# A change to a kernel

A Trainium2 kernel in Tile. Each change is traced through the code before it is run; then its result is given, and at the end why.

## The inputs

From the reference program:

~~~python
D_MODEL = 1024
BATCH = 1
SEQ = 512
DEPTH = 2
HEAD_DIM = 64
A_GROUPS = ((128, 1), (512, 4), (2048, 16))
A_HEADS_PER_GROUP = 4
A_HEADS = A_HEADS_PER_GROUP * len(A_GROUPS)
A_WIDTH = A_HEADS * HEAD_DIM
B_HEADS = D_MODEL // HEAD_DIM
B_WIDTH = B_HEADS * HEAD_DIM
N_A = DEPTH // 2
N_B = DEPTH - N_A
D_FF = 2816
CONV_W = 3
ROPE_DIM = HEAD_DIM // 4
ROPE_THETA = 500000.0
BLK = 128
EPS = 1e-6
NEG = -1e30
kernel_name = "yoco_dilated_fox_convffn_trunk"
_drawn_inputs = setup_inputs
def setup_inputs(seed: int = 0) -> dict:
    key = jax.random.key(seed)
    ks = jax.random.split(key, 14)
    def nrm(k, shape, fan_in):
        return jax.random.normal(k, shape, jnp.float32) * fan_in ** -0.5
    return {
        "x": jax.random.normal(ks[0], (BATCH, SEQ, D_MODEL), jnp.float32),
        "norm_gains": 1.0 + 0.05 * jax.random.normal(ks[1], (DEPTH, 4, D_MODEL), jnp.float32),
        "w_qkv_a": nrm(ks[2], (N_A, D_MODEL, 3 * A_WIDTH), D_MODEL),
        "w_o_a": nrm(ks[3], (N_A, A_WIDTH, D_MODEL), A_WIDTH),
        "w_q_b": nrm(ks[4], (N_B, D_MODEL, B_WIDTH), D_MODEL),
        "w_o_b": nrm(ks[5], (N_B, B_WIDTH, D_MODEL), B_WIDTH),
        "kv_norm": 1.0 + 0.05 * jax.random.normal(ks[6], (D_MODEL,), jnp.float32),
        "w_kvf": nrm(ks[7], (D_MODEL, 2 * B_WIDTH + B_HEADS), D_MODEL),
        "b_f": 3.0 + 0.5 * jax.random.normal(ks[8], (B_HEADS,), jnp.float32),
        "w_up": nrm(ks[9], (DEPTH, D_MODEL, 2 * D_FF), D_MODEL),
        "conv_w": nrm(ks[10], (DEPTH, CONV_W, 2 * D_FF), CONV_W),
        "conv_b": 0.01 * jax.random.normal(ks[11], (DEPTH, 2 * D_FF), jnp.float32),
        "w_down": nrm(ks[12], (DEPTH, D_FF, D_MODEL), D_FF),
    }
def setup_inputs(seed=0):
    import zlib
    import numpy as np
    out = dict(_drawn_inputs(seed))
    spreads = {}
    factors = {'conv_b': 4.734}
    for name, (base, spread) in spreads.items():
        noise = np.random.default_rng([zlib.crc32(name.encode()), seed]).standard_normal(out[name].shape)
        drawn = base * np.exp(spread * noise) if base else spread * noise
        out[name] = __import__('jax').numpy.asarray(drawn.astype(out[name].dtype))
    for name, factor in factors.items():
        out[name] = (out[name] * factor).astype(out[name].dtype)
    return out
~~~

## The kernel

This version passes the check below. Parts that the changes do not touch are left out, as marked.

~~~python
import itertools
from contextlib import ExitStack
import concourse.bass as bass
import concourse.tile as tile
from concourse import mybir
from concourse.masks import make_identity
from concourse._compat import with_exitstack
F32 = mybir.dt.float32
F32R = mybir.dt.float32r
BF16 = mybir.dt.bfloat16
AF = mybir.ActivationFunctionType
ALU = mybir.AluOpType
D = 1024
T = 512
NB = 4
KD = D // 128
HD = 64
DFF = 2816
NF = DFF // 128
# ... lines 20 to 26 stand in the diff
LAST = 3
FILL = 26
class Weights:
    def __init__(self, nc, new_raw, new_pair, pieces):
        self.nc, self.new_raw, self.new_pair, self.pieces = nc, new_raw, new_pair, pieces
        self.ahead, self.ahead_dma = 4, 2
        self.raw, self.ready, self.half_done = {}, {}, []
        self.kept, self.added = {}, set()
        self.n_dma = self.n_split = self.n_get = 0
    def load(self, n):
        while self.n_dma < min(n, len(self.pieces)):
            raw = self.new_raw(self.n_dma)
            for dst, src in self.pieces[self.n_dma](raw):
                self.nc.sync.dma_start(dst, src)
            self.raw[self.n_dma] = raw
            self.n_dma += 1
    def high(self, minus=False):
        if self.n_split < len(self.pieces):
            self.load(self.n_split + 1 + self.ahead_dma)
            raw, pair = self.raw.pop(self.n_split), self.new_pair()
            for s in HALVES[self.n_split < 2]:
                self.nc.scalar.copy(pair[:, 0, s], raw[:, s])
            if minus:
                self.nc.scalar.activation(pair[:, 1], raw, AF.Copy, scale=-1.0)
            self.half_done.append((raw, pair))
    def low(self):
        if self.half_done:
            raw, pair = self.half_done.pop()
            for s in HALVES[self.n_split < 2]:
                self.nc.vector.tensor_tensor(pair[:, 1, s], raw[:, s], pair[:, 0, s].bitcast(F32), ALU.subtract)
            if self.n_split in self.kept:
                self.kept[self.n_split] = raw
            self.ready[self.n_split] = (pair[:, 0], pair[:, 1])
            self.n_split += 1
    def take(self, k):
        self.load(self.n_split + k + self.ahead_dma)
        raws = [self.raw.pop(self.n_split + i) for i in range(k)]
        self.n_split += k
        return raws
    def low_added(self):
        if self.half_done:
            raw, pair = self.half_done.pop()
# ... lines 69 to 71 left out
    def high_added(self):
        self.high(True)
        self.low_added()
    def split(self, n):
        while self.n_split < min(n, len(self.pieces)):
            if self.n_split in self.added:
                self.high_added()
                continue
            self.high()
            self.low()
    def get(self):
        self.n_get += 1
        self.split(self.n_get + self.ahead - 1)
        return self.ready.pop(self.n_get - 1)
@with_exitstack
def trunk_kernel(ctx, tc, x, norm_gains, w_qkv_a, w_o_a, w_q_b, w_o_b, kv_norm, w_kvf, b_f,
                 w_up, conv_w, conv_b, w_down, rope, out):
    nc = tc.nc
    act, dve, pool, pe, sp = nc.scalar, nc.vector, nc.gpsimd, nc.tensor, nc.sync
# ... lines 91 to 96 left out
    def t8(shape, dt=F32, name="t8"):
        return p8.tile(shape, dt, tag="t8", name=name)
    def t4(shape, dt=F32, name="t4"):
        return p4.tile(shape, dt, tag="t4", name=name)
# ... lines 101 to 139 left out
    dT = [tc.dram_tile([ND, 128, 2048], F32, name=f"dT{l}") for l in range(2)]
    def add_ffn(l):
        starts.append(len(pieces))
        for c in range(NF):
            if c in SEVEN:
# ... lines 145 to 149 left out
        for j in range(ND):
# ... lines 151 to 153 left out
        add_rows(w_down[l], range(1, NF, 2))
# ... lines 155 to 176 left out
    def new_raw(n):
        if n >= 6:
            return t4([128, 1024], name="wraw")
        if n % 2 == 0:
            early.append(t8([128, 2, 1024], name="wearly"))
        return early[-1][:, n % 2]
    W = Weights(nc, new_raw, lambda: t8([128, 2, 1024], F32R, name="w"), pieces)
    W.kept = {v0: None, v0 + 1: None}
    W.added = {n + i for n in starts for i in range(2 * SEVEN[0])}
    ctx.enter_context(tc.manual_schedule())
    h = cst.tile([128, NB, D], F32, name="h")
    H2 = (slice(0, 512), slice(512, 1024))
    def load_x(b, i):
        sp.dma_start(h[:, b, H2[i]], xv[b * 128:(b + 1) * 128, H2[i]])
    def load_gain(src, name):
        t = t4([128, D], name=name)
        sp.dma_start(t, bass.AP(tensor=src.tensor, offset=src.offset, ap=[[0, 128], [1, D]]))
# ... lines 194 to 204 left out
    sp.dma_start(g_rows, norm_gains[0, 0].rearrange("(k p) -> k p", p=128))
# ... lines 206 to 215 left out
    rp = t4([128, 8, 32], name="rope")
    sp.dma_start(rp, rope)
# ... lines 218 to 232 left out
    def mm3(o, ah, al, bh, bl, first, last, shared=False):
        pe.matmul(o, ah, bh, start=first, stop=False, skip_group_check=shared)
        pe.matmul(o, ah, bl, start=False, stop=False, skip_group_check=shared)
        pe.matmul(o, al, bh, start=False, stop=last, skip_group_check=shared)
    def rstd_h(b, r=None):
# ... lines 238 to 242 left out
        r = small(1, "rs") if r is None else r
        dve.reciprocal(r, sd)
        return r
    def normed(b, r, gain):
        xn = t4([128, D], name="xn")
        for s, g in zip(H2, gain):
            dve.scalar_tensor_tensor(xn[:, s], h[:, b, s], r, g, ALU.mult, ALU.mult)
        return xn
    def by_half(gain):
        return [gain[:, s] for s in H2]
    class Mix:
        def __init__(self, gain):
            self.gain, self.st = gain, {}
        def half(self, b, n, hf, o):
            self.part(b, n, o, H2[hf], n == 1)
        def part(self, b, n, o, s, last):
            if n == 0:
                self.st[b] = (small(2, "ss"), t4([128, D], name="mix"), small(1, "sd"), small(1, "vr"))
# ... lines 261 to 265 left out
            elif n == 0:
# ... lines 267 to 270 left out
        def add(self, b, parts=(slice(0, D),), done=None):
            _, m, sd, _ = self.st.pop(b)
            r = small(1, "rs")
            dve.reciprocal(r, sd)
            for s in parts:
                dve.scalar_tensor_tensor(h[:, b, s], m[:, s], r, h[:, b, s], ALU.mult, ALU.add)
                if done is not None:
                    done(s)
    def new_xT(name):
        hi = [t8([128, 4, T], F32R, name=f"{name}h{i}") for i in range(2)]
        lo = [t8([128, 4, T], F32R, name=f"{name}l{i}") for i in range(2)]
        return hi, lo
    def transpose_in(b, xn, xT):
        pts = []
        for i in range(2):
            pt = bank([128, 4, 128], name="xt_ps")
            pts.append(pt)
            for k in range(4):
                pe.transpose(pt[:, k, :], xn[:, (4 * i + k) * 128:(4 * i + k + 1) * 128], ident)
            s = slice(b * 128, b * 128 + 128)
            hi, lo = xT[0][i], xT[1][i]
            act.copy(hi[:, :, s], pt)
            dve.tensor_tensor(lo[:, :, s], pt, hi[:, :, s].bitcast(F32), ALU.subtract)
        return pts
    def xs(xT, kc, s):
        return xT[0][kc // 4][:, kc % 4, s], xT[1][kc // 4][:, kc % 4, s]
    def feat_mm(w, xT, o, s):
        wh, wl = (t.rearrange("p (k c) -> p k c", k=8) for t in w)
        for kc in range(KD):
            bh, bl = xs(xT, kc, s)
            mm3(o[:, s], wh[:, kc, :], wl[:, kc, :], bh, bl, kc == 0, kc == KD - 1)
    ALL, LO, HI = slice(0, 512), slice(0, 256), slice(256, 512)
    class Proj:
# ... lines 304 to 310 left out
        def step(self, kc, b, hf):
            ah, al = self.get_act(kc)
            w = self.weight(kc)
            s = slice(b * 128, b * 128 + 128)
            if kc == 0:
                self.banks[b, hf] = bank([128, 512], name="acc")
            mm3(self.banks[b, hf], ah[:, s], al[:, s], w[0][:, H2[hf]], w[1][:, H2[hf]], kc == 0, kc == self.KC - 1)
        def both(self, kc, b):
            if (kc, b) not in self.done:
                self.done.add((kc, b))
                for hf in range(2):
                    self.step(kc, b, hf)
        def finish(self, bd, ahead, hook=None):
            n = self.KC - self.R
            if hook is None:
# ... lines 326 to 332 left out
                    if b == 2:
                        hook()
                    for kc in range(n):
                        self.both(kc, b)
            for b in range(NB):
                for hf in range(2):
                    for i in range(self.R):
                        if b == 0 and hf == 0:
                            W.ahead = ahead + self.R - i
                        self.step(n + i, b, hf)
                    bd.half(b, hf, hf, self.banks[b, hf])
            W.ahead = 4
    class Boundary:
        order = (0, 1, 2, 3)
# ... lines 347 to 354 stand in the diff
            if n == 0:
                if i >= 2:
# ... lines 357 to 362 stand in the diff
            self.r[b] = rstd_h(b)
            self.xn[b] = normed(b, self.r[b], by_half(self.gain_next))
        def transpose(self, b):
# ... lines 366 to 373 stand in the diff
                return
            if b == 2:
                self.high = t8([128, 2, 4, 256], name="xsum")
            dve.tensor_tensor(self.high[:, 0, :, s], pts[0], self.low[:, 0, :, s], ALU.subtract)
            dve.tensor_tensor(self.high[:, 1, :, s], pts[1], self.high[:, 0, :, s], ALU.subtract)
        def sums(self):
            x, y = self.low, self.high
            dve.tensor_tensor(x[:, 0], x[:, 0], y[:, 1], ALU.subtract)
            dve.tensor_tensor(x[:, 1], x[:, 1], y[:, 1], ALU.subtract)
    class SharedBoundary(Boundary):
        order = (2, 3, 0, 1)
        def __init__(self, gain_mix, gains, name):
            super().__init__(gain_mix, None, name)
            self.gains = gains
        def half(self, i, n, hf, o):
            b = self.order[i]
            self.mix.half(b, n, hf, o)
            if (i, n) == (3, 0):
                self.transpose(self.order[1], lambda: self.norm(self.order[2]))
            elif n == 0 and i >= 1:
                self.norm(self.order[i - 1])
            if n == 1:
                self.mix.add(b)
            if (i, n) == (2, 1):
                self.transpose(self.order[0])
        def norm(self, b):
            self.r[b] = rstd_h(b)
            self.xn[b] = xn = t4([128, D], name="xn")
            dve.tensor_scalar(xn, h[:, b, :], self.r[b], None, ALU.mult)
        def transpose(self, b, later=None):
            if self.xT is None:
                self.xT = new_xT(self.name)
                self.nT = [t8([128, 4, T], name=f"nT{i}") for i in range(2)]
                self.kept = t8([128, 2, 2, 4, 128], name="xkept")
                self.xf = {}
            xn, s = self.xn.pop(b), slice(b * 128, b * 128 + 128)
            pts, xfs = [], []
            for i in range(2):
                pt = bank([128, 4, 128], name="xt_ps")
                for k in range(4):
                    pe.transpose(pt[:, k, :], xn[:, (4 * i + k) * 128:(4 * i + k + 1) * 128], ident)
                xf = self.kept[:, b - 2, i] if b >= 2 else t2([128, 4, 128], name="xf")
                dve.tensor_tensor(xf, pt, self.gains[:, 4 * i:4 * i + 4, None].to_broadcast([128, 4, 128]), ALU.mult)
                pts.append(pt)
                xfs.append(xf)
            for i, xf in enumerate(xfs):
                hi, lo = self.xT[0][i][:, :, s], self.xT[1][i][:, :, s]
                act.copy(hi, xf)
                dve.tensor_tensor(lo, xf, hi.bitcast(F32), ALU.subtract)
            if later is not None:
                later()
            for i, pt in enumerate(pts):
# ... lines 426 to 428 left out
        def sums(self, b):
# ... lines 430 to 438 left out
        def split_early(self, n):
            t = t8([128, 2, 4, 256], F32R, name="xs")
            for b in range(2):
                self.split_sum(t, self.xf[b][1 if n == 1 else 0], (slice(None), slice(None), slice(b * 128, b * 128 + 128)))
# ... lines 443 to 447 left out
        def split_late(self, i):
            t = t8([128, 2, 4, 256], F32R, name="xs")
# ... lines 450 to 454 left out
        def second(self, xT, kc):
            n, g = self.nT[kc // 4][:, kc % 4, :], self.gains[:, 8 + kc:9 + kc]
            hi, lo = xs(xT, kc, ALL)
            act.activation(hi, n, AF.Identity, scale=g)
            dve.scalar_tensor_tensor(lo, n, g, hi.bitcast(F32), ALU.mult, ALU.subtract)
    class Final:
        order = (2, 3, 0, 1)
# ... lines 462 to 464 left out
        def out(self, b):
            self.mix.add(b, H2, lambda s: sp.dma_start(outv[b * 128:(b + 1) * 128, s], h[:, b, s]))
        def half(self, i, n, hf, o):
            self.mix.half(self.order[i], n, hf, o)
            if n and i != 2:
                self.out(self.order[i])
        def part(self, b, n, o, s):
            self.mix.part(b, n, o, s, n == 2)
            if n != 1:
                self.out(b if n else self.order[2])
    def first_products(bd, n):
        bd.norm(3)
        outs = [bank([128, T], name="first") for _ in range(n)]
        ws = []
        for i, o in enumerate(outs):
            ws.append(W.get())
# ... lines 481 to 488 stand in the diff
    def load_conv(l):
        rows = t2([44, 4, 128], name="cv_rows")
        for j in range(3):
            sp.dma_start(rows[:, j, :], conv_w[l, j].rearrange("(c p) -> c p", p=128))
        sp.dma_start(rows[:, 3, :], conv_b[l].rearrange("(c p) -> c p", p=128))
        return rows
    def conv_columns(rows):
        pc = bank([128, 4, 44], name="cv_ps")
        for j in range(4):
            pe.transpose(pc[:, j, :], rows[:, j, :], ident[:44, :44])
        cp = sml.tile([128, 4, 44], F32, tag="conv", name="conv", bufs=2)
        dve.tensor_copy(cp, pc)
        return cp
    def down_sums(pairs, place, queue, lag, behind):
        live, n = [], len(pairs)
        for i in range(n + lag + behind):
            if i < n:
                l, j = pairs[i]
                a, b = place()
                live.append((a, b))
                r = w_down[l][j * 256:j * 256 + 256, :].rearrange("(c p) d -> c p d", p=128)
                sp.dma_start(a, r[0])
                sp.dma_start(b[:, 0:512], r[1, :, 512:1024])
                sp.dma_start(b[:, 512:1024], r[1, :, 0:512])
            if 0 <= i - lag < n:
                a, b = live[i - lag]
                dve.tensor_tensor(a[:, 0:512], a[:, 512:1024], a[:, 0:512], ALU.subtract)
                dve.tensor_tensor(a[:, 512:1024], b[:, 0:512], a[:, 512:1024], ALU.subtract)
                dve.tensor_tensor(b[:, 0:512], b[:, 0:512], a[:, 0:512], ALU.subtract)
                dve.tensor_tensor(b[:, 512:1024], b[:, 512:1024], b[:, 0:512], ALU.subtract)
            i -= lag + behind
            if i >= 0:
                l, j = pairs[i]
                for q, t in enumerate(live[i]):
                    queue[min(i, len(queue) - 1)].dma_start(dT[l][j, :, q * 1024:q * 1024 + 1024], t)
            yield
    def in_one():
        t = t8([128, 2, 1024], name="dsums")
        return t[:, 0], t[:, 1]
    def in_two():
        return [t4([128, 1024], name="dsums") for _ in range(2)]
    def ffn(l, bd, cp, nxt, ahead):
        hD = tc.dram_tile([NF, 128, T], F32, name="hD")
        sD = tc.dram_tile([ND, 128, 256], F32, name="sD")
# ... lines 533 to 539 left out
        def taps(c, banks, between=None):
            bb = t4([128, 2, T], name="bb")
            for i, ch in ((0, c), (1, NF + c)):
                first_tap(bb, i, banks[i], ch)
                other_taps(bb, i, banks[i], ch)
                if i == 0 and between is not None:
                    between()
            return bb
        gated = []
        def product():
            if gated:
                c, bb = gated.pop()
                hc[c] = t2([128, T], name="hc")
                pool.tensor_tensor(hc[c], bb[:, 0, :], bb[:, 1, :], ALU.mult)
                if c - 1 in hc:
                    pool.dma_start(hD[c - 1], hc.pop(c - 1))
        def glu(c, bb):
            act.activation(bb[:, 0, :], bb[:, 0, :], AF.Gelu_apprx_tanh)
            gated.append((c, bb))
        def post(c, banks, between=None, bb=None):
            product()
            if bb is None:
                bb = taps(c, banks, between)
            else:
                first_tap(bb, 0, banks[0], c)
                other_taps(bb, 0, banks[0], c)
            glu(c, bb)
        xT = None
        XA, XB = [], []
        def split_sums():
            src = {"T1": bd.high[:, 0], "T2": bd.high[:, 1], "T3": bd.low[:, 0], "T4": bd.low[:, 1]}
            bd.low = bd.high = None
            for X, parts in ((XB, (("T2", HI), ("T4", LO))), (XA, (("T3", HI), ("T1", LO)))):
                X += [t8([128, 4, T], F32R, name="xsh"), t8([128, 4, T], F32R, name="xsl")]
                for name, s in parts:
                    t = src.pop(name)
                    act.copy(X[0][:, :, s], t)
                    dve.tensor_tensor(X[1][:, :, s], t, X[0][:, :, s].bitcast(F32), ALU.subtract)
                    del t
                    yield
        halves = {}
        def seven_weights(c):
            r0, r1 = W.take(2)
            a = t8([128, 2, 512], F32R, name="wa")
            act.copy(a[:, 0], r0[:, 0:512])
            yield
            act.activation(a[:, 1], r0[:, 0:512], AF.Copy, scale=-1.0)
            pool.dma_start(a[:, 1], r0[:, 0:512], accum_op=ALU.add)
            yield
            b = t8([128, 2, 1024], F32R, name="w")
            act.copy(b[:, 0], r1)
            yield
# ... lines 592 to 596 left out
            del a, b
            yield
            sb = t4([128, 1024], name="wsum")
            dve.tensor_tensor(r0[:, 0:512], r0[:, 512:1024], r0[:, 0:512], ALU.subtract)
            dve.tensor_tensor(sb.rearrange("p (q c) -> p q c", q=2), r0.rearrange("p (q c) -> p q c", q=2),
                              r1[:, None, 512:1024].to_broadcast([128, 2, 512]), ALU.add)
            u = t8([128, 2, 1024], F32R, name="w")
            act.copy(u[:, 0], sb)
            yield
            dve.tensor_tensor(r0[:, 512:1024], r1[:, 0:512], sb[:, 0:512], ALU.subtract)
            v = t8([128, 2, 1024], F32R, name="w")
            act.copy(v[:, 0], r0)
            del r1
            w["S2"], w["S1"] = (u[:, :, H].rearrange("p s (k c) -> p s k c", k=4) for H in H2)
            w["S3"], w["S4"] = (v[:, :, H].rearrange("p s (k c) -> p s k c", k=4) for H in H2)
            yield
            dve.tensor_tensor(u[:, 1], sb, u[:, 0].bitcast(F32), ALU.subtract)
            del u, sb
# ... lines 615 to 629 stand in the diff
                return
            if c not in gens:
# ... lines 632 to 647 stand in the diff
            pair_load(j + 1)
            k = acts[j]
            dve.tensor_tensor(k[:, s3_], k[:, a11], k[:, s1_], ALU.subtract)
            dve.tensor_tensor(k[:, s1_], k[:, s1_], k[:, s2_], ALU.add)
            dve.tensor_tensor(k[:, s2_], k[:, s1_], k[:, a11], ALU.subtract)
            pool.dma_start(sD[j], k[:, s2_])
        def pair_highs(j):
            raws[j] = [*W.take(2), acts.pop(j)]
            one[j] = [t8([128, 2, 1024], F32R, name="w") for _ in range(3)]
            for w, r in zip(one[j], raws[j]):
                act.copy(w[:, 0], r)
        def pair_lows(j):
            parts = [*zip(one[j], raws.pop(j))]
            for w, r in (parts[2], parts[0], parts[1]):
                dve.tensor_tensor(w[:, 1], r, w[:, 0].bitcast(F32), ALU.subtract)
        def load_two(j):
            if j < ND:
                later2[j] = k, r4 = t4([128, 768], name="dact2"), t2([128, 512], name="dt4")
                sp.dma_start(k[:, 0:256], sD[j])
                sp.dma_start(k[:, 256:768], hD[2 * j + 1])
                sp.dma_start(r4, dT[l][j, :, 1536:2048])
        def pair_two(j):
            if j >= ND:
# ... lines 671 to 673 left out
            k, r4 = later2.pop(j)
            w, ac = t8([128, 2, 1024], F32R, name="w"), t8([128, 2048], F32R, name="w")
# ... lines 676 to 686 left out
        def product_of(o, a, q, w, c, bp, first=False):
            s = slice(q * 256 + bp * 128, q * 256 + bp * 128 + 128)
            mm3(o, a[0][:, s], a[1][:, s], w[0][:, c], w[1][:, c], first, False, True)
# ... lines 690 to 696 left out
        def combine_one(bp):
            a, b, c, d = db[bp, 0], db[bp, 1], db[bp + 2, 0], db[bp + 2, 1]
            p1, u, u3 = (t2([128, 512], name="dsum") for _ in range(3))
# ... lines 700 to 709 left out
        def p_12(j, bp, part=slice(0, 512)):
            product_of(db[bp, 1][:, part], two[j][0], 0, two[j][1], slice(512 + part.start, 512 + part.stop), bp)
# ... lines 712 to 714 left out
        def run(steps):
            for _ in steps:
                pass
        def down(nxt, ahead):
            pair_highs(3)
# ... lines 720 to 722 left out
            for j in range(1, ND - 2):
# ... lines 724 to 726 left out
                if j + 3 < ND:
                    pair_sums(j + 3)
                    pair_lows(j + 2)
                    pair_highs(j + 3)
                elif j + 3 == ND:
# ... lines 732 to 735 left out
            for bp in range(2):
                for j in (ND - 2, ND - 1):
# ... lines 738 to 740 left out
            one.clear()
# ... lines 742 to 746 left out
            last = range(ND - LAST, ND)
            for j in range(2, ND - 2):
                for bp in range(2):
                    p_21(j, bp)
                if 2 <= j - 2 < ND - LAST - 2:
                    p_1(j - 2, 0)
                    p_1(j - 2, 1)
                    two.pop(j - 2)
                pair_two(j + 3)
            W.n_get += 3 * ND
            for i, b in enumerate(nxt.order):
                if ahead and i < 2:
                    W.split(W.n_split + 1)
                if b >= 2:
                    nxt.half(i, 0, 1, db[b, 1])
                    for j in range(ND - 2, ND):
# ... lines 763 to 769 left out
                if nxt.narrow and i == NB - 1:
                    for n, (start, stop) in enumerate(((512, 768), (0, 512), (768, 1024))):
                        for j in last:
                            if start:
                                p_12(j, b, slice(start - 512, stop - 512))
# ... lines 775 to 777 left out
                        nxt.part(b, n, o, slice(start, stop))
# ... lines 779 to 790 left out
        def up(w, o, kcs):
            wh, wl = (t.rearrange("p (k c) -> p k c", k=8) for t in w)
            for kc in kcs:
                bh, bl = xs(xT, kc, ALL)
                mm3(o, wh[:, kc, :], wl[:, kc, :], bh, bl, kc == 0, kc == KD - 1)
        base = W.n_get
        S0 = SEVEN[0]
        W.ahead = 2 * S0 - 3
        first = first_products(bd, 4)
        xT = bd.xT
        W.ahead = 1
        W.split(base + 2 * S0)
        bd.sums()
        step(S0, 4)
        for _ in split_sums():
            pass
# ... lines 807 to 816 stand in the diff
            banks = [bank([128, T], name="up") for _ in range(2)]
            prod(banks[0][:, HI], halves[c].pop("A11"), (xT[0][0], xT[1][0], LO), True)
            s1 = t2([128, 256], name="csum")
            act.copy(s1, banks[0][:, HI])
            return banks, s1
# ... lines 822 to 830 stand in the diff
                banks, s1 = opened
                opened = None
                w = halves.pop(c)
                W.n_get += 2
                o1, o2, o3, o4 = banks[0][:, LO], banks[0][:, HI], banks[1][:, LO], banks[1][:, HI]
                u2, s7 = (t2([128, 256], name="csum") for _ in range(2))
                prod(o2, w.pop("S2"), (*XB, HI))
                prod(o3, w.pop("S3"), (*XA, HI), True)
                product()
                bb = half_taps or t4([128, 2, T], name="bb")
                cb, prev = before
                for i, ch in ((1, NF + cb), (0, cb)):
                    if i == 0 or half_taps is None:
                        first_tap(bb, i, prev[i], ch)
                        other_taps(bb, i, prev[i], ch)
                half_taps = None
                step(n)
                act.copy(u2, o2)
                step(n)
                prod(o1, w.pop("A12"), x21)
                prod(o2, w.pop("S1"), (*XA, LO))
                glu(cb, bb)
                act.copy(s7, o3)
                if m in SEVEN:
                    step(m, 2)
                if n in SEVEN:
                    step(n)
                dve.tensor_tensor(o1, o1, s1, ALU.add)
                if m in SEVEN:
                    step(m)
                prod(o3, w.pop("A22"), (*XB, LO))
                dve.tensor_tensor(o4, o2, s7, ALU.add)
                dve.tensor_tensor(o3, o3, u2, ALU.add)
                if n in SEVEN:
                    step(n)
                half_taps = t4([128, 2, T], name="bb")
                first_tap(half_taps, 1, banks[1], NF + c)
                if m in SEVEN:
                    opened = open_seven(m)
                    step(m)
# ... lines 871 to 877 stand in the diff
                banks = [bank([128, T], name="up") for _ in range(2)]
                for s in range(2):
                    if s == 0 and begun:
                        w, banks[0] = begun
                        up(*begun, range(4, KD))
# ... lines 883 to 902 stand in the diff
                pair_sums(0)
        post(*before, lambda: pair_lows(1))
        pair_highs(2)
        pair_sums(3)
        pair_lows(2)
        product()
        pool.dma_start(hD[NF - 1], hc.pop(NF - 1))
        down(nxt, ahead)
        W.ahead = 4
    st0 = sml.tile([128, 4, 8], F32, tag="st0", name="st0", bufs=1)
    st = sml.tile([128, 3, 4, 8], F32, tag="st", name="st", bufs=1)
    xT = new_xT("xa")
    xP = new_xT("xp")
    xn = {}
# ... lines 917 to 923 left out
    def reorder(i, *blocks):
        for b in blocks:
            for part in range(2):
                src = by_fourth(xT[part][i][:, :, b * 128:b * 128 + 128])
                dst = xP[part][i].rearrange("p k (r l) -> p k r l", r=4)[:, :, :, b * 32:b * 32 + 32]
                pool.tensor_copy(dst, src.bitcast(F32))
    def ax(g, b, kc):
        return xs(xP if g else xT, kc, slice(b * 128, b * 128 + 128))
    qks, qkT, PT, V = {}, {}, {}, {}
    def qk_post(g, b, o):
        if b == 0:
            qks[g] = t8([128, 4, 8, HD], name=f"qk{g}")
# ... lines 936 to 946 left out
    def qk_transpose(g, b):
# ... lines 948 to 951 left out
        if b == 0:
            qkT[g] = t8([128, 4, 4, 128], name=f"qkT{g}")
        dve.tensor_copy(qkT[g][:, b], o)
    P = {}
    def softmax(g, b, hd, s, mask, p):
        keep = st[:, g, b] if g else st0[:, b]
        dve.tensor_tensor_reduce(p, s, mask, -0.125, BIG, ALU.add, ALU.min, keep[:, hd:hd + 1])
        act.activation(p, p, AF.Exp, bias=keep[:, hd:hd + 1], scale=-1.0, accum_out=keep[:, 4 + hd:5 + hd])
    def scores(g, b):
# ... lines 961 to 964 left out
        for hh in range(2):
            hs_ = slice(64 * hh, 64 * hh + 64)
# ... lines 967 to 982 left out
    def p_transpose(g, b):
        if b == 0:
            PT[g] = [t8([128, 4, 4, 128], name=f"PT{g}_{i}") for i in range(2 if g == 0 else 1)]
        for pr in range(len(PT[g])):
            p = P.pop((g, b, pr))
# ... lines 988 to 998 left out
    def stat_out():
        sp.dma_start(sd.rearrange("(b p) c -> p b c", p=128), st0)
    def stat_in():
        sp.dma_start(st[:, 0], sd.rearrange("(l r) c -> l r c", r=4))
    fac = {}
    def factors():
# ... lines 1005 to 1017 left out
        for g in range(3):
            fac[g] = t4([128, 4, 4, HD], name="fac")
            (pool.tensor_copy if g else dve.tensor_copy)(fac[g], f[:, g, :, :, None].to_broadcast([128, 4, 4, HD]))
    ow = {}
    def pv(g, pr):
        o = bank([128, T], name="o_ps")
        for b in range(4):
            for hh in range(2):
                hd = 2 * pr + hh
                ov = o[64 * hh:64 * hh + 64, b * 128:(b + 1) * 128]
                vs = slice(hd * 64, hd * 64 + 64)
# ... lines 1029 to 1047 left out
    def combine(g, pr):
        t = ow.pop((g, pr))
        if pr == 0:
            OT[g] = t8([128, 2, 2, T], F32R, name=f"OT{g}")
        act.copy(OT[g][:, 0, pr, :], t)
        dve.tensor_tensor(OT[g][:, 1, pr, :], t, OT[g][:, 0, pr, :].bitcast(F32), ALU.subtract)
    def v_proj0(between):
        banks = []
        ws = [[t.rearrange("p (k c) -> p k c", k=4) for t in W.get()] for _ in range(2)]
        for b in range(4):
# ... lines 1058 to 1064 left out
            if b == 1:
                V[0] = t4([128, 4, 256], name="V0")
            if b % 2:
                for i in range(2):
                    act.activation(V[0][:, b - 1 + i, :], banks[b // 2][:, i], AF.Copy, scale=scale_of(0, b - 1 + i))
                for f in between[b // 2]:
# ... lines 1071 to 1074 left out
    W.ahead = 1
# ... lines 1076 to 1085 left out
    def split0(b, i, ks=range(4)):
        s = slice(b * 128, b * 128 + 128)
        parts = [(xT[0][i][:, k, s], xT[1][i][:, k, s], x_ps.pop((b, 4 * i + k)),
# ... lines 1089 to 1096 left out
    def qk0(b, *pieces, between=None):
# ... lines 1098 to 1100 left out
        for s in pieces:
# ... lines 1102 to 1104 left out
            for x, w, k in ((0, wh, 0), (1, wh, 0), (0, wh, 1), (1, wh, 1), (0, wl, 0), (0, wl, 1)):
                kc = 2 * s + k
                if w is wh and x == 0 and k and between is not None:
                    between()
                pe.matmul(o, ax(0, b, kc)[x], w[:, k, :], start=kc == 0 and x == 0 and w is wh,
                          stop=kc == KD - 1 and w is wl)
# ... lines 1111 to 1116 left out
    qk0(0, 0, between=L(transpose0, 1, 0))
    split0(1, 0, (0, 1))
    split0(0, 0, (2, 3))
    qk0(1, 0, between=L(transpose0, 2, 0))
# ... lines 1121 to 1124 left out
    qk0(0, 1, between=L(transpose0, 3, 0))
# ... lines 1126 to 1156 left out
    W.ahead = 4
    qk_post(0, 3, qk_banks[3])
    sums = down_sums([(1, 6), (1, 7)], in_two, [sp], 1, 3)
    next(sums)
# ... lines 1161 to 1163 left out
    def wide_proj(g, name, post, between, late=None):
        banks = [bank([128, T], name=name) for _ in range(4)]
        for s in range(4):
# ... lines 1167 to 1170 left out
            for b in range(4):
# ... lines 1172 to 1175 left out
                if s == 3:
                    post(g, b, banks[b])
            for f in between[s]:
                f()
            next(down0)
    def v_post(g, b, o):
        if b == 0:
            for i in (1, 2):
                V[i] = t4([128, 4, 256], name=f"V{i}")
        act.activation(V[1][:, b, :], o[:, 0:256], AF.Copy, scale=scale_of(1, b))
        dve.tensor_scalar(V[2][:, b, :], o[:, 256:512], scale_of(1, b), None, ALU.mult)
    down0 = down_sums([(0, j) for j in range(10)], in_one, [sp], 1, 1)
    v_proj0([[L(qk_transpose, 0, 0), L(qk_transpose, 0, 1)],
             [L(qk_transpose, 0, 2), L(qk_transpose, 0, 3), L(scores, 0, 0), L(scores, 0, 1), L(next, sums)]])
    wide_proj(1, "qk_ps", qk_post, [
        [L(p_transpose, 0, 0)],
        [L(scores, 0, 2), L(scores, 0, 3), L(p_transpose, 0, 1), L(next, sums)],
        [L(p_transpose, 0, 2), L(next, sums)],
        [stat_out, L(p_transpose, 0, 3), L(next, sums)]])
    wide_proj(2, "qk_ps", qk_post, [
        [L(qk_transpose, 1, 0), L(qk_transpose, 1, 1), L(next, sums)],
# ... lines 1197 to 1212 left out
    pv(2, 1)
    weigh(1, 0)
    combine(0, 1)
    weigh(1, 1)
    combine(1, 0)
    weigh(2, 0)
    combine(1, 1)
    weigh(2, 1)
    rows = load_conv(0)
    grow = t2([16, 128], name="g_rows")
    sp.dma_start(grow[0:8, :], kv_norm.rearrange("(k p) -> k p", p=128))
    sp.dma_start(grow[8:16, :], norm_gains[1, 0].rearrange("(k p) -> k p", p=128))
    gcol = sml.tile([128, 16], F32, tag="gcol", name="gcol", bufs=1)
    cp = []
# ... lines 1227 to 1237 stand in the diff
    wfg = sml.tile([128, 8, 32], F32, tag="wfg", name="wfg", bufs=1)
    pool.memset(wfg, 0.0)
    dve.tensor_tensor(wfg[:, :, 0:16], wf, gcol[:, 0:8, None].to_broadcast([128, 8, 16]), ALU.mult)
    bfc = sml.tile([128, 1], F32, tag="bfc", name="bfc", bufs=1)
    pool.memset(bfc, 0.0)
    for q in range(4):
        sp.dma_start(bfc[32 * q:32 * q + 16], b_f.rearrange("(p o) -> p o", o=1))
    bd2 = SharedBoundary(load_gain(norm_gains[0, 3], "gain03"), gcol, "xk")
    def values(banks, w, s, blocks):
        for b in blocks:
            for k in range(2):
                kc = 2 * s + k
                ah, al = xs(bd2.xT, kc, slice(b * 128, b * 128 + 128))
                mm3(banks[b], ah, al, w[0][:, k, :], w[1][:, k, :], kc == 0, kc == KD - 1, True)
# ... lines 1252 to 1263 left out
    bd2.early = lambda: first_value(bd2.order[0])
    ffn(0, bd, cp[0], bd2, 4)
# ... lines 1266 to 1268 left out
    def keys(c):
        o = bank([128, T], name="k_ps")
        feat_mm(W.get(), bd2.xT, o, ALL)
        keep_keys(c, o)
    def keep_keys(c, o):
        if c % 2 == 0:
            kst[c // 2] = t8([128, 4, T], F32R, name=f"kst{c // 2}")
# ... lines 1276 to 1279 left out
    def gates():
# ... lines 1281 to 1288 left out
        yield
# ... lines 1290 to 1292 left out
        yield
# ... lines 1294 to 1298 left out
        yield
# ... lines 1300 to 1303 left out
        for q in range(4):
            r = slice(32 * q, 32 * q + 16)
            dve.tensor_tensor(zz[:, q * 128:q * 128 + 128], z[r], lg[r], ALU.subtract)
        yield
# ... lines 1308 to 1312 left out
        yield
    Vt = {}
    def keep_values(hf, b, o):
        if hf not in Vt:
            Vt[hf] = t8([128, 4, 512], name=f"Vt{hf}")
# ... lines 1318 to 1321 left out
    def load_ck(j, queue=sp):
        t = t4([128, 2, T], name="ck")
# ... lines 1324 to 1339 left out
    def q_high(j):
        if j >= 8:
            return
        if j % 2 == 0:
            qT[j // 2] = t8([128, 2, 2, T], F32R, name="qst")
        act.copy(query_parts(j)[0], qps[j][0])
    def q_low(j):
# ... lines 1347 to 1349 left out
        dve.tensor_tensor(lo, qps.pop(j)[0], hi.bitcast(F32), ALU.subtract)
    first, second = bd2.order[:2], bd2.order[2:]
# ... lines 1352 to 1354 left out
    def split_raw(raw):
        w = t8([128, 2, 1024], F32R, name="w")
# ... lines 1357 to 1359 left out
    W.ahead = 1
    chain = [W.kept.pop(v0 + s) for s in range(2)]
    for s in range(2):
        add_rows_to(chain[s], 2 * s, 1)
    first_value(first[1])
# ... lines 1365 to 1368 left out
    t3 = [t4([128, 1024], name="wraw") for _ in range(2)]
    for s in range(2):
        sp.dma_start(by_two(t3[s]), values_cols(2 * s, 1))
        add_rows_to(t3[s], 4 + 2 * s, 1)
    values(va, wv[2], 2, first)
    bd2.transpose(second[0])
    values(va, wv[3], 3, first)
    wv.clear()
    ko, kw = {}, {}
    def key_half(c, half):
        if c not in ko:
            ko[c], kw[c] = bank([128, T], name="k_ps"), W.get()
        feat_mm(kw[c], bd2.xT, ko[c], half)
    key_half(0, HI)
    bd2.transpose(second[1])
    bd2.sums(second[0])
# ... lines 1385 to 1387 left out
    keep_keys(0, ko.pop(0))
    del kw[0]
    W.split(W.n_split + 1)
    key_half(1, LO)
    keep_keys(1, ko.pop(1))
    del kw[1]
    bd2.sums(second[1])
    bd2.split_early(1)
    keys(2)
    next(gate)
# ... lines 1398 to 1402 left out
    def sums_mm(o, S, w, s, bp):
        t = slice(bp * 128, bp * 128 + 128)
# ... lines 1405 to 1416 left out
    del w1
# ... lines 1418 to 1422 left out
    next(gate)
    all_sums(vc, bd2.S3, w3)
    del w3, t3
# ... lines 1426 to 1428 left out
    def combine_values(bp):
        b, c, d, p = vb[bp], vc[bp], vd[bp], p1.pop(2 + bp)
        u, u3 = (t2([128, 512], name="vsum") for _ in range(2))
# ... lines 1432 to 1442 left out
    del w2, S2
    w4 = [split_raw(raw) for raw in chain]
    del chain
    for b in first:
        keep_values(0, b, va[b])
    for bp in range(2):
        for s in range(2):
            t = slice(bp * 128, bp * 128 + 128)
            for k in range(2):
                kc = 2 * s + k
                mm3(vb[bp], S4[:, 0, kc, t], S4[:, 1, kc, t], w22[s][0][:, k, :], w22[s][1][:, k, :], False, False, True)
        keep_values(1, 2 + bp, vb[bp])
        keep_values(1, bp, vd[bp])
    del w22, S4
    W.ahead = 2
    W.split(W.n_split + 1)
    for bp in range(2):
        for s in range(2):
            for k in range(2):
                kc = 4 + 2 * s + k
                ah, al = xs(bd2.xT, kc, slice(bp * 128, bp * 128 + 128))
# ... lines 1464 to 1470 stand in the diff
                q_part(0, i)
                if i == 0:
                    next(gate)
                if i == 1:
                    next(down1)
            q_high(0)
            q_low(0)
        keys(c)
        if c < 6:
            W.split(W.n_split + 1)
            for kc in range(4 * c - 16, 4 * c - 12):
                if kc % 4 == 0:
                    for part, name in zip(xTq, ("xqh", "xql")):
                        part.append(t8([128, 4, T], F32R, name=f"{name}{kc // 4}"))
# ... lines 1485 to 1492 stand in the diff
    cq = sml.tile([128, 4, 16], F32, tag="cq", name="cq", bufs=1)
    dve.tensor_copy(cq, cqp)
    next(down1)
    load_ck(0)
    prob = {}
    bia = {}
    def f_bias(j, i):
        n = (i + 1) * 128
        bias = t4([128, 2, T], name="bias")
        for hh in range(2):
            hd = 2 * j + hh
            pool.tensor_scalar(bias[:, hh, :n], cks[j][:, hh, :n], -1.0, cq[:, i, hd:hd + 1], ALU.mult, ALU.add)
        pool.affine_select(bias[:, :, n - 128:n], bias[:, :, n - 128:n], pattern=[[0, 2], [-1, 128]],
                           compare_op=ALU.is_ge, fill=NEG, base=0, channel_multiplier=1)
        bia[j, i] = bias
    def f_scores(j, i0):
        if i0 == 0:
            o = [bank([128, 2, 256], name="s_ps") for _ in range(2)]
            s = [[o[hh][:, i] for hh in range(2)] for i in range(2)]
        else:
            s = [[bank([128, T], name="s_ps") for _ in range(2)] for _ in range(2)]
        q, k = query_parts(j), key_parts(j)
        for i in range(2):
            nn = max((i0 + i + 1) * 128, 256)
            qs = slice((i0 + i) * 128, (i0 + i + 1) * 128)
            for n, (a, b) in enumerate(((0, 0), (1, 0), (0, 1))):
                for hh in range(2):
                    rows = slice(64 * hh, 64 * hh + 64)
                    pe.matmul(s[i][hh][:, :nn], q[a][rows, qs], k[b][rows, :nn], start=n == 0, stop=n == 2)
        return s
    def f_exp(j, i, s):
        n = (i + 1) * 128
        p = bia.pop((j, i))
# ... lines 1526 to 1540 left out
    def f_transpose(j, i):
        p, _ = prob.pop((j, i))
# ... lines 1543 to 1554 left out
    def f_pv(j, i):
# ... lines 1556 to 1564 left out
        del pT[j, i, 0], pT[j, i, 1]
    def f_out_high(j):
        o = ops[j]
        if j % 2 == 0:
            OTb[j // 2] = t8([128, 2, 2, T], F32R, name=f"OTb{j // 2}")
        t = OTb[j // 2]
        act.copy(t[:, 0, j % 2, :], o)
    def f_out_low(j):
        o, t = ops.pop(j), OTb[j // 2]
        dve.tensor_tensor(t[:, 1, j % 2, :], o, t[:, 0, j % 2, :].bitcast(F32), ALU.subtract)
    def sums_between(l, j):
        t = t8([128, 2, 1024], name="dsums")
# ... lines 1577 to 1581 left out
        yield
        dve.tensor_tensor(a[:, 0:512], a[:, 512:1024], a[:, 0:512], ALU.subtract)
        yield
        dve.tensor_tensor(a[:, 512:1024], b[:, 0:512], a[:, 512:1024], ALU.subtract)
        yield
        dve.tensor_tensor(b[:, 0:512], b[:, 0:512], a[:, 0:512], ALU.subtract)
        dve.tensor_tensor(b[:, 512:1024], b[:, 512:1024], b[:, 0:512], ALU.subtract)
        yield
        pool.dma_start(dT[l][j].rearrange("p (q d) -> p q d", q=2), t)
        yield
# ... lines 1592 to 1595 left out
    W.ahead, W.ahead_dma = 1, 1
# ... lines 1597 to 1602 left out
    next(down1)
    M = len(pairs)
    sums, idle = {}, itertools.repeat(None)
    for j, m in ((2, 2), (3, 6), (4, 10), (5, 14)):
        g = sums_between(1, j)
        for i in ((m, 1), (m + 1, 1), (m + 1, 2), (m + 2, 0), (m + 2, 1)):
            sums[i] = g
    for m in range(M + 2):
# ... lines 1611 to 1627 left out
        for a in range(2):
# ... lines 1629 to 1633 left out
            next(sums.get((m, a), idle))
# ... lines 1635 to 1642 left out
            if live and (j, i) >= (6, 1):
                W.low()
            if live and (j, i) >= (6, 0) and W.n_split < wo + 4:
                W.high()
        if live and i0 == 0:
            q_low(j + 1)
            if j < 6:
                W.high(minus=True)
        if live and i0 == 2 and j:
            f_out_low(j - 1)
        next(sums.get((m, 2), idle))
    f_out_low(7)
    W.ahead, W.ahead_dma = 4, 2
    cp = conv_columns(load_conv(1))
    bd = Boundary(load_gain(norm_gains[1, 1], "gain11"), load_gain(norm_gains[1, 2], "gain12"), "xc")
    po.finish(bd, 4)
    ffn(1, bd, cp, Final(load_gain(norm_gains[1, 3], "gain13")), 0)
# ... lines 1660 to 1690 left out
~~~

## The check

Each version is built for the chip and then run in the instruction-level simulator with its race detector on. The run must end, and the outputs must be finite and agree with the reference within bounds. A version can fail by a data race, a semaphore race, a deadlock, NaN or inf, wrong values, a read of memory that it has not written, or a refusal by the build. The simulator fills memory that was never written with NaN and refuses most reads of bytes that still belong to an earlier tile. Tile gives a tile its slot at its first write; tiles of one tag take their slots in the order in which the code first writes them, while other ready work may be reordered; a deadlock over slots is found when the kernel is built.

## Change 1, to the kernel above

~~~diff
--- before.py
+++ after.py
@@ -20,7 +20,7 @@
 EPS = 1e-6
 NEG = -1e30
 BIG = 3.0e38
-SEVEN = tuple(range(3, 19))
+SEVEN = tuple(range(3, 21))
 ND = NF // 2
 WARM = 6, 3
 HALVES = [(slice(0, 1024),), (slice(0, 512), slice(512, 1024))]
@@ -347,8 +347,8 @@
         narrow = False
         def __init__(self, gain_mix, gain_next, name):
             self.mix, self.gain_next, self.name = Mix(gain_mix), gain_next, name
-            self.xn, self.r = {}, {}
-            self.xT = None
+            self.xn, self.r, self.pts = {}, {}, {}
+            self.xT, self.beside = None, iter(())
         def half(self, i, n, hf, o):
             b = self.order[i]
             self.mix.half(b, n, hf, o)
@@ -357,6 +357,9 @@
                     self.transpose(self.order[i - 2])
                 if i >= 1:
                     self.norm(self.order[i - 1])
+                if i >= 2:
+                    self.keep(self.order[i - 2])
+                next(self.beside, None)
             else:
                 self.mix.add(b)
         def norm(self, b):
@@ -366,8 +369,9 @@
             if self.xT is None:
                 self.xT = new_xT(self.name)
                 self.low = t8([128, 2, 4, 256], name="xlow")
-            pts = transpose_in(b, self.xn.pop(b), self.xT)
-            s = slice(b % 2 * 128, b % 2 * 128 + 128)
+            self.pts[b] = transpose_in(b, self.xn.pop(b), self.xT)
+        def keep(self, b):
+            pts, s = self.pts.pop(b), slice(b % 2 * 128, b % 2 * 128 + 128)
             if b < 2:
                 for i, pt in enumerate(pts):
                     act.copy(self.low[:, i, :, s], pt)
@@ -481,8 +485,10 @@
             feat_mm(ws[i], bd.xT, o, LO)
             if i == 0:
                 bd.transpose(2)
+                bd.keep(2)
             if i == 2:
                 bd.transpose(3)
+                bd.keep(3)
         for w, o in zip(ws, outs):
             feat_mm(w, bd.xT, o, HI)
         return outs
@@ -615,15 +621,11 @@
             yield
             dve.tensor_tensor(v[:, 1], r0, v[:, 0].bitcast(F32), ALU.subtract)
         def plain_weights(c):
-            for _ in range(2):
-                if c < NF - 2:
-                    W.high_added()
-                else:
-                    W.high()
-                    yield
-                    W.low()
-                if c < NF - 2:
-                    yield
+            W.high_added()
+            yield
+            W.high()
+            yield
+            W.low()
         gens = {}
         def step(c, n=1):
             if c >= NF or c < 0:
@@ -632,16 +634,12 @@
                 gens[c] = (seven_weights if c in SEVEN else plain_weights)(c)
             for _ in range(n):
                 next(gens[c], None)
-        def prepare(c, part):
-            n = c + 2
-            if n < NF and n not in SEVEN:
-                step(n, 2 if part == 0 and n < NF - 2 else 1)
         acts, one, two, raws, later2 = {}, {}, {}, {}, {}
         H = slice(0, 512), slice(512, 1024)
         a11, s1_, s3_, s2_ = (slice(i * 256, i * 256 + 256) for i in range(4))
         def pair_load(j):
             if j < ND:
-                acts[j] = k = t8([128, 1024], name="dact")
+                acts[j] = k = (t8 if j > 1 else t4)([128, 1024], name="dact")
                 sp.dma_start(k[:, 0:512], hD[2 * j])
                 sp.dma_start(k[:, s2_], hD[2 * j + 1, :, 256:512])
         def pair_sums(j):
@@ -807,10 +805,8 @@
         step(S0, 2)
         post(0, first[0:2])
         step(S0, 2)
-        post(1, first[2:4])
-        del first
         begun = opened = half_taps = None
-        before = None
+        before = 1, first[2:4]
         def prod(o, w, x, start=False):
             half_mm(o, w, x[0:2], x[2], start)
         def open_seven(c):
@@ -822,9 +818,6 @@
         for c in range(2, NF):
             if c == NF - 4:
                 pair_load(0)
-            if c == NF - 3:
-                sums = down_sums([(l, ND - 1), (1, 8 + l)], in_one, [pool], 1, 0)
-                next(sums)
             m, n = c + 1, c + 2
             if c in SEVEN:
                 x21, x22 = [(xT[0][i], xT[1][i], s) for i, s in ((1, LO), (1, HI))]
@@ -871,7 +864,11 @@
                 else:
                     begun = W.get(), bank([128, T], name="up")
                     up(*begun, range(4))
-                    step(n)
+                    XA.clear()
+                    XB.clear()
+                    step(m)
+                    pair_highs(0)
+                    pair_sums(1)
                 other_taps(half_taps, 1, banks[1], NF + c)
                 prod(o2, w.pop("S4"), x22)
             else:
@@ -883,20 +880,18 @@
                         begun = None
                     else:
                         up(W.get(), banks[s], range(KD))
-                    if c == NF - 2:
-                        next(sums)
-                    if s == 0 and before:
+                    if s == 0 and m in SEVEN:
+                        opened = open_seven(m)
+                        step(n, 2)
+                    if s == 0:
                         post(*before, (lambda: pair_lows(0)) if c == NF - 1 else None, half_taps)
                         half_taps = None
                         if c >= NF - 2:
                             pair_highs(c - NF + 2)
                             pair_sums(c - NF + 3)
-                    if s == 0:
-                        prepare(c, 0)
-                        if m in SEVEN:
-                            opened = open_seven(m)
-                    prepare(c, 1 + s)
-                    if n in SEVEN:
+                    if n not in SEVEN:
+                        step(n, 2 - s)
+                    elif s == 1:
                         step(n, 2)
             before = c, banks
             if c == NF - 3:
@@ -1227,11 +1222,13 @@
     def late():
         combine(2, 0)
         combine(2, 1)
+        next(bd.beside)
         cp.append(conv_columns(rows))
         pg = bank([128, 16], name="g_ps")
         pe.transpose(pg, grow, ident[:16, :16])
         dve.tensor_copy(gcol, pg)
     bd = Boundary(load_gain(norm_gains[0, 1], "gain01"), load_gain(norm_gains[0, 2], "gain02"), "xb")
+    bd.beside = down_sums([(0, ND - 1)], in_one, [sp], 1, 1)
     Proj(6, 4, lambda kc: (OT[kc // 2][:, 0, kc % 2, :], OT[kc // 2][:, 1, kc % 2, :])).finish(bd, 4, late)
     wf = t2([128, 8, 16], name="wf")
     sp.dma_start(wf, w_kvf[:, 2048:2064].rearrange("(k p) c -> p k c", p=128))
@@ -1464,7 +1461,7 @@
                 mm3(vc[bp], ah, al, w4[s][0][:, k, :], w4[s][1][:, k, :], False, False, True)
         keep_values(0, bp, vc[bp])
     del w4
-    down1 = down_sums([(1, j) for j in range(2)], in_two, [pool, sp], 1, 1)
+    down1 = down_sums([(1, j) for j in (8, 9, 10, 0, 1)], in_two, [pool] * 4 + [sp], 1, 1)
     for c in range(4, 8):
         if c == 7:
             for i in range(4):
@@ -1485,8 +1482,7 @@
                 bd2.second(xTq, kc)
         if c < 6:
             next(gate)
-        if c == 6:
-            next(down1)
+        next(down1)
     cqp = bank([128, 4, 16], name="cq_ps")
     for b in range(4):
         pe.transpose(cqp[:, b, :], c8[0][:, b * 128:(b + 1) * 128], ident[:16, :16])
~~~

### Trace

1. The hunks, in order. NF = 22, ND = 11.
- `SEVEN` becomes 3..20, so c = 19 and 20 take the seven-product path; only c = 2 and 21 stay plain in the loop.
- `Boundary.__init__` gains `pts` and `beside`.
- `half` adds `keep(order[i-2])` after `norm`, and `next(self.beside, None)`.
- `transpose` is split; `keep` reads the two "xt_ps" banks into `low` or `high` (t8).
- `first_products` calls `keep(2)` and `keep(3)`.
- `plain_weights`: `high_added`, yield, `high`, yield, `low`.
- `prepare` goes; `acts[0]` and `acts[1]` move to tag t4.
- `post(1, ...)` is deferred through `before`; `del first` goes.
- The `sums` generator inside `ffn` goes (dT[l][10], dT[1][8+l]).
- The last seven trip adds `XA.clear()`, `XB.clear()`, `step(m)`, `pair_highs(0)`, `pair_sums(1)`.
- The plain branch is reordered.
- `late` starts `bd.beside`, which makes dT[0][10].
- `down1` covers layer-1 pairs 8, 9, 10, 0, 1 and steps on every c.

2. `keep`. `half` with n = 0 runs `transpose(0)`, `keep(0)` at i = 2 and `transpose(1)`, `keep(1)` at i = 3. `first_products` does blocks 2 and 3. Each `self.pts.pop(b)` follows its `self.pts[b] = transpose_in(...)`, and `low` is written for both column halves before `keep(2)` reads it. Two banks are held across one `norm`, when blocks 0 and 1 have already handed four "acc" banks to `mix.half`. `SharedBoundary` overrides `half` and `transpose` and never reaches `keep`.

3. Are all dT rows still made? Layer 0: `down0` gives 0..9, `beside` gives 10. `beside` has n + lag + behind = 3 trips: load in `late`, subtractions at i = 0, store at i = 1; further calls use the default None. Layer 1: 6, 7 from `sums`, 2..5 from `sums_between`, and 8, 9, 10, 0, 1 from `down1`. `down1` needs 5 + 2 = 7 trips. Calls: end of c = 4, 5, 6; `if i == 1` at c = 7; end of c = 7; after `cq`; before `M = len(pairs)`. That is 7, and the old count (c = 6, i == 1, two later) was the 4 needed then. The seventh trip stores pair (1, 1) on `sp`. Coverage is complete and no StopIteration arises.

4. Weight pieces, counted from `base`. Channel 20 takes pieces 40, 41 at its first `step(n)` in c = 18. At c = 19, n = 21: the two unconditional `step(n)` calls run `high_added` (piece 42, n_split = 43) and `high` (piece 43 half done); the guarded ones are skipped. At c = 20, `W.n_get += 2` gives 42; `W.get()` makes it 43, `split(43)` is idle with ahead = 1, and piece 42 is popped. `step(m)` runs `W.low()`, n_split = 44. `pair_highs(0)` takes 44, 45, the first down pieces. At c = 21, s = 1, `W.get()` pops 43. The indices agree.

5. Steps of `seven_weights`. Channel 4 gets `step(n, 2)` at s = 0 and at s = 1 of c = 2, four in all as before, then 2 + 1 + 1 as m. Channel 20 gets four as n at c = 18 and four as m at c = 19, the last after `open_seven(20)`. At c = 21, `step(23, ...)` returns on `c >= NF`.

6. c = 2 and PSUM. At s = 0, `first[2:4]` (2 banks), `banks[0]`, and the first bank of `open_seven(3)` are in use; `post(1, first[2:4], None, None)` then drains two. At most 6 of 8 banks are live. Does the missing `del first` pin four banks through `down`, where `combine_one` names eight `db` banks? The names `before`, `prev` and `o1`..`o4` stay bound to six banks while `down` is called in the printed code, so a bound name does not hold a slot; the last read of each `first` bank is in `post`.

7. Order of the pair calls. `pair_load(0)` at c = 18; `pair_sums(0)` at the end of c = 19 loads `acts[1]`. At c = 20, `pair_highs(0)` pops `acts[0]`, and `pair_sums(1)` finds `acts[1]` and loads hD[4], hD[5], stored many trips earlier. At c = 21, `pair_highs(1)`, `pair_sums(2)`. `[128, 1024]` fp32 is 4 KiB a partition, the size of most other t4 tiles. These calls line up with the old sequence.

8. Who writes the low halves of `one[0]`? `pair_highs` writes only `act.copy(w[:, 0], r)`. The writer of `w[:, 1]` is `pair_lows`. The only call for j = 0 is the callback in `post(*before, (lambda: pair_lows(0)) if c == NF - 1 else None, half_taps)`. In `post`, the callback is used only in `if bb is None: bb = taps(c, banks, between)`; the `else` branch runs `first_tap` and `other_taps` and ignores `between`. Before the change the last seven trip was c = 18, c = 19 consumed `half_taps` and set it to None, and c = 21 went through `taps`. Now c = 20 is a seven trip and sets `half_taps = t4([128, 2, T], name="bb")`, so at c = 21 `bb` is not None. `pair_lows(0)` is not called.

9. Is it called later? After the loop come `pair_lows(1)` (through `taps`, since no `bb` is passed) and `pair_lows(2)`; `down` calls `pair_lows(j + 2)` from j = 1. Lines 720 to 722 are left out, but they are unchanged, and a second `raws.pop(0)` in the passing version would have raised. So the three t8 tiles of `one[0]` keep 4 KiB a partition each unwritten. `product_of` passes `a[1][:, s]` and `w[1][:, c]` to `mm3`, whose second matmul reads `bl` and third reads `al`. The lines that hand `one[j]` to `product_of` are left out; the printed readers use both halves. The tiles get their slots at the `act.copy`, in a tag that has cycled through weight pairs since the start, so those bytes belong to an earlier tile and the simulator refuses the read, in the first `down`, layer 0.

10. Slots. At c = 20, three t8 tiles of `one[0]` and `acts[2]` are first written while xT, S4 and the pairs for pieces 42, 43 are live; the readers of XA and XB are all issued earlier. `down1` holds up to six t4 tiles, and `beside` one t8 during `finish`. The pool sizes are in left-out lines, so no total can be formed and a slot deadlock at build remains possible but unshown.

11. Weighing. Steps 2 to 7 close. Step 10 is a possible build-time deadlock that the printed lines do not establish. Steps 8 and 9 give a fault on every schedule: the TensorE matmuls of pair 0 in `down` read low halves that nothing wrote. The build should go through, and the run should stop at that read of stale tile bytes, before any NaN or wrong value reaches the output.

Verdict before the run: it reads memory that it has not written, or goes out of bounds (chance of passing: 4 in 100).

### Result

The version read memory that it had not written, or went out of bounds.

~~~text
RuntimeError: Attempt to read data for sbuf tensor w_4701 (id: 467) accessed memory that's potentially conflicting with
  - w_4288 (line 98, id: 432)
~~~

## Trying a fix

Steps 8 and 9 found this. The message fits them: w_4701 is likely one of the three "w" tiles of one[0], whose low half nothing writes, and w_4288 the earlier tile whose bytes remain. The else branch of post must run between; that serves any caller passing both arguments.

~~~diff
--- before.py
+++ after.py
@@ -570,4 +570,6 @@
                 first_tap(bb, 0, banks[0], c)
                 other_taps(bb, 0, banks[0], c)
+                if between is not None:
+                    between()
             glu(c, bb)
         xT = None
~~~

At c = 21 pair_lows(0) now runs once, before pair_highs(1), and writes all three low halves; no other call passes both a callback and half_taps. The two raw pieces and acts[0] stay in use longer, from pair_highs(0) to this post, beside acts[1], half_taps, the gated bb and two pieces loaded ahead. The t4 pool size is not printed, so a slot deadlock remains the main risk, though post makes no new t4 tile here. Chance of passing: 80 in 100.

The patched version passed the check.

The run confirms that the dropped callback was the fault: the build goes through and the outputs agree with the reference. It does not show the margin of the t4 pool, whose size is not printed. The patch cures the fault, since the low halves are now written before use; nothing of the change is given up, and the code shows no other place to mend. The patched version was not run on a chip.

## Why change 1 failed

The rule that decides the case comes from the code and the message: a tile's bytes must be written before they are read, and a callback that is the sole writer of part of a tile has to run on the branch taken.

Before the change `SEVEN` ended at 18, so c = 19 used up `half_taps` and c = 21 went through `taps`, which ran the callback.

By the code, a chip would also multiply stale bytes into pair 0 of the down projection; the size of that error is not run.

The trace in hindsight. The verdict was right. Steps 8 and 9 decided it, and both hold; the repair restores exactly the callback that step 8 found dropped.

Step 9 rested on left-out lines for the path from `one[j]` to `product_of`; a refused read of a tile "w" fits it, while "layer 0" stays likely only. Step 3's count of 7 is safe against the left-out lines: the generator had 4 trips before the change, so a further `next(down1)` there would have raised StopIteration in the passing version. Step 6's claim that a bound name holds no slot was an inference from the passing code.

The failing version built and reached the simulator, which settles for it the slot deadlock left open in step 10 and the bank doubt of step 6. The patched version passes too, with `first` still bound and the raw pieces of pair 0 in use for longer.

To carry over. When a change moves the boundary between two loop paths, recheck which branch each helper takes on the last trips, and confirm that a callback passed to it still runs in that branch, above all when it is the sole writer of part of a tile.
